# A change to a kernel

A Trainium2 kernel in raw Bass. Each change is traced through the code before it is run; then its result is given, and at the end why.

## The inputs

From the reference program:

~~~python
D_MODEL = 1024
BATCH = 1
SEQ = 256
DEPTH = 1
DEC_BATCH = 1
DEC_SEQ = 512
PAST_LEN = 128
MIX_WIDTH = D_MODEL
HG_HEADS = 4
HG_KEY_DIM = 128
HG_VAL_DIM = (MIX_WIDTH // 2) // HG_HEADS
HG_FWIDTH = HG_HEADS * HG_KEY_DIM
HG_WIDTH = HG_HEADS * HG_VAL_DIM
HG_CHUNK = 64
DA_HEADS = 4
DA_QK_DIM = 64
DA_VAL_DIM = 2 * DA_QK_DIM
DA_QK_WIDTH = DA_HEADS * 2 * DA_QK_DIM
DA_WIDTH = DA_HEADS * DA_VAL_DIM
ROT_DIM = DA_QK_DIM // 4
ROPE_THETA = 500000.0
Q_BLOCK = 128
N_EXPERTS = 16
CAPACITY_FACTOR = 2
D_FF = 2816
NORM_EPS = 1e-6
IN_WIDTHS = (HG_FWIDTH, HG_FWIDTH, HG_FWIDTH, HG_WIDTH, HG_WIDTH, DA_QK_WIDTH, DA_QK_WIDTH, DA_WIDTH)
IN_WIDTH = HG_FWIDTH * 3 + HG_WIDTH * 2 + DA_QK_WIDTH * 2 + DA_WIDTH
kernel_name = "hymba_hgrn2_diffattn_ec_moe_encoder"
_drawn_inputs = setup_inputs
def setup_inputs(seed: int = 0) -> dict:
    key = jax.random.key(seed)
    ks = jax.random.split(key, 20)
    def nrm(k, shape, scale):
        return jax.random.normal(k, shape, jnp.float32) * scale
    def gain(k, shape):
        return 1.0 + 0.02 * jax.random.normal(k, shape, jnp.float32)
    return {
        "x_prompt": nrm(ks[0], (BATCH, SEQ, D_MODEL), 1.0),
        "x_sample": nrm(ks[1], (DEC_BATCH, DEC_SEQ, D_MODEL), 1.0),
        "norm1_w": gain(ks[2], (DEPTH, D_MODEL)),
        "w_in": nrm(ks[3], (DEPTH, D_MODEL, IN_WIDTH), D_MODEL ** -0.5),
        "hg_lb_fwd": nrm(ks[4], (DEPTH + 1, HG_FWIDTH), 0.1),
        "hg_lb_bwd": nrm(ks[5], (DEPTH + 1, HG_FWIDTH), 0.1),
        "hg_norm_w": gain(ks[6], (DEPTH, HG_VAL_DIM)),
        "q_norm_w": gain(ks[7], (DEPTH, DA_QK_DIM)),
        "k_norm_w": gain(ks[8], (DEPTH, DA_QK_DIM)),
        "lambda_q1": nrm(ks[9], (DEPTH, DA_QK_DIM), 0.1),
        "lambda_k1": nrm(ks[10], (DEPTH, DA_QK_DIM), 0.1),
        "lambda_q2": nrm(ks[11], (DEPTH, DA_QK_DIM), 0.1),
        "lambda_k2": nrm(ks[12], (DEPTH, DA_QK_DIM), 0.1),
        "subln_w": gain(ks[13], (DEPTH, DA_VAL_DIM)),
        "w_out": nrm(ks[14], (DEPTH, MIX_WIDTH, D_MODEL), MIX_WIDTH ** -0.5),
        "norm2_w": gain(ks[15], (DEPTH, D_MODEL)),
        "router_w": nrm(ks[16], (DEPTH, D_MODEL, N_EXPERTS), D_MODEL ** -0.5),
        "w1": nrm(ks[17], (DEPTH, N_EXPERTS, D_MODEL, D_FF), D_MODEL ** -0.5),
        "w3": nrm(ks[18], (DEPTH, N_EXPERTS, D_MODEL, D_FF), D_MODEL ** -0.5),
        "w2": nrm(ks[19], (DEPTH, N_EXPERTS, D_FF, D_MODEL), D_FF ** -0.5),
    }
def setup_inputs(seed=0):
    import zlib
    import numpy as np
    out = dict(_drawn_inputs(seed))
    spreads = {}
    factors = {'hg_lb_fwd': 8.0,
     'hg_lb_bwd': 8.0,
     'hg_norm_w': 4.407,
     'q_norm_w': 3.783,
     'k_norm_w': 4.399,
     'lambda_q1': 5.688,
     'lambda_k1': 8.0,
     'subln_w': 3.867,
     'norm2_w': 4.108,
     'lambda_q2': 7.163,
     'lambda_k2': 8.0}
    for name, (base, spread) in spreads.items():
        noise = np.random.default_rng([zlib.crc32(name.encode()), seed]).standard_normal(out[name].shape)
        drawn = base * np.exp(spread * noise) if base else spread * noise
        out[name] = __import__('jax').numpy.asarray(drawn.astype(out[name].dtype))
    for name, factor in factors.items():
        out[name] = (out[name] * factor).astype(out[name].dtype)
    return out
~~~

## The kernel

This version passes the check below. Parts that the changes do not touch are left out, as marked.

~~~python
from contextlib import ExitStack
import numpy as np
import concourse.bass as bass
from concourse import mybir
F32 = mybir.dt.float32
F32R = mybir.dt.float32r
U32 = mybir.dt.uint32
U8 = mybir.dt.uint8
ALU = mybir.AluOpType
ACT = mybir.ActivationFunctionType
AX = mybir.AxisListType
P = 128
D = 1024
KT = D // P
PROMPT, SAMPLE = 256, 512
T = PROMPT + SAMPLE
TILES = T // P
PROMPT_TILES = PROMPT // P
HEADS = 4
# ... lines 20 to 27 left out
SAMPLE_TILES = 4
# ... lines 29 to 39 left out
STEPS = 1 + NL
GROUP = 2
PREPS = [(step, g * GROUP + i) for g in range(HEADS // GROUP) for step in range(STEPS + 1) for i in range(GROUP)]
LUS = [u for u in PREPS if u[0] < STEPS]
KEY_BUFS = 3
SPARSE = 8
PREP_AT = [3 * (i + 1) for i in range(SPARSE)] + [26 + i * 34 // 28 for i in range(len(PREPS) - SPARSE)]
LU_AT = [PREP_AT[PREPS.index(u)] for u in LUS]
PRODUCTS = {2: 0, 4: 384, 8: 576, 16: 672, 32: 720, 64: 744}
STAGES = 4
STATE_UNITS = [(0, 0), (1, 1), (0, 2), (1, 5), (0, 3), (1, 4), (0, 4), (1, 3)]
ATT_UNITS = TILES * HEADS
GLA_AT = 1
# ... lines 53 to 61 stand in the diff
EXPERTS = 16
GROUPS = [(0, SAMPLE_TILES), (SAMPLE_TILES, TILES)]
FF = 2816
FT = FF // P
CAP_P, CAP_S = 2 * PROMPT // EXPERTS, 2 * SAMPLE // EXPERTS
CAPS = [CAP_S, CAP_P]
WIDTHS = [SAMPLE, PROMPT]
SAMPLE_ROUNDS = CAP_S // 8
ROUNDS_DURING = 6
SLOTS = CAP_P + CAP_S
BLOCK_W = [1024, 1024, 768]
BLOCK_AT = [0, 1024, 2048]
BLOCK_KT = [[3, 3, 2], [3, 3, 2], [4, 4]]
# ... lines 75 to 84 left out
CHUNK = 3 * D
# ... lines 86 to 89 left out
def build(nc, x, norm1, w_in, lbf, lbb, hgw, qw, kw, lams, subw, w_out, norm2, rw, w1, w3, w2,
# ... lines 91 to 94 left out
    def sem(name):
        return perm.enter_context(nc.semaphore(name))
# ... lines 97 to 120 left out
    neg_max = sb(perm, "neg_max", [P, ATT_UNITS, 2])
    exp_sum = sb(perm, "exp_sum", [P, ATT_UNITS, 2])
    exp_r = sb(perm, "exp_r", [P, ATT_UNITS, 2])
# ... lines 124 to 126 left out
    raw_w = sb(left0, "raw_w", [P, KT, HC])
# ... lines 128 to 131 left out
    x_in = sb(first, "x_in", [P, TILES, D])
    x_scaled = sb(first, "x_scaled", [P, TILES, D])
    norm1_bc = sb(first, "norm1_bc", [P, D])
# ... lines 135 to 137 left out
    mixed = sb(mixed_stack, "mixed", [P, TILES, D])
# ... lines 139 to 146 left out
    before = ExitStack()
# ... lines 148 to 155 left out
    xh = sb(right, "x_high", [P, KT, T], F32R, "right")
    xlo = sb(right, "x_low", [P, KT, T], F32R, "right")
    wh, wl = [None, None], [None, None]
    for i in (1, 0):
        wh[i] = sb(right, f"w_high{i}", [P, KT, HC], F32R, "right")
        wl[i] = sb(right, f"w_low{i}", [P, KT, HC], F32R, "right")
# ... lines 162 to 168 left out
    wo_raw = [sb(att, f"wo_raw{i}", [P, D], side="right") for i in range(2)]
    sq_o = sb(att, "sq_o", [P, D], side="right")
# ... lines 171 to 175 left out
    woh, wol = [None] * KT, [None] * KT
    def w_out_parts(ks):
        for k in ks:
            woh[k] = sb(outp, f"wo_high{k}", [P, D], F32R)
        for k in ks:
            wol[k] = sb(outp, f"wo_low{k}", [P, D], F32R)
    w_out_parts(range(4))
    hg = [sb(outp, f"hg{i}", [P, HW]) for i in range(2)]
    w_out_parts(range(WO_EARLY, KT))
    x_again = [sb(outp, f"x_again{i}", [P, D]) for i in range(2)]
    mth = [sb(outp, f"mix_high{i}", [P, KT, P], F32R) for i in range(2)]
    mtl = [sb(outp, f"mix_low{i}", [P, KT, P], F32R) for i in range(2)]
    xtt = [sb(outp, "h_t0", [P, KT, P])]
    w_out_parts(range(4, WO_EARLY))
    xtt += [sb(outp, "h_t1", [P, KT, P])]
    norm2_bc = sb(outp, "norm2_bc", [P, D])
    norm2_t = sb(outp, "norm2_t", [P, KT])
    rw_sb = sb(outp, "router_w", [P, KT, EXPERTS])
# ... lines 194 to 210 left out
    xe = sb(moe, "xe", [SLOTS, D])
    xeh = sb(moe, "xe_high", [P, KT, SLOTS], F32R)
    xel = sb(moe, "xe_low", [P, KT, SLOTS], F32R)
    y_sb = sb(moe, "y_rows", [SLOTS, D])
# ... lines 215 to 217 left out
    pair = [perm.enter_context(nc.psum_tensor(f"pair{i}", [P, 1024], F32)) for i in range(4)]
    PA, PB, PC, PD = pair
# ... lines 220 to 278 left out
    pt_mm = sem("probs_transposed")
    pt_ev = sem("probs_t_evacuated")
    pv_mm = sem("pv_mm")
    ao_ev = sem("attention_out")
    go_mm = sem("gla_mm")
    go_ev = sem("gla_out")
    o_sq = sem("out_squares")
    o_red = sem("out_squares_used")
    g_sq = sem("gla_squares")
    g_red = sem("gla_squares_used")
    o_std = sem("out_std")
    o_v = sem("out_v")
    o_eps = sem("out_eps_squares")
# ... lines 292 to 297 stand in the diff
    mix_rdy = sem("mix_ready")
    mt_mm = sem("mix_transposed")
    mth_done = sem("mix_high_done")
    mtl_done = sem("mix_low_done")
    wo_mm = sem("wo_mm")
    h_done = sem("h_done")
    h_sq = sem("h_squares")
    h_out = [sem(f"h_out{t}") for t in range(TILES)]
    h_mean = sem("h_mean_squares")
    h_std = sem("h_std")
    h_rstd = sem("h_rstd")
    rw_done = sem("router_w_scaled")
    xt_done = sem("xt_done")
# ... lines 311 to 338 left out
    y_free = sem("y_rows_free")
    NCONST = 5
    def tile(t):
        return slice(t * P, (t + 1) * P)
    def mixes_to(i):
        return sum(1 for step, _ in LUS[:i + 1] if step > 0)
    def products_to(i):
        step, h = PREPS[i]
        return sum(1 for s, _ in PREPS[:PREPS.index((step - 1, h)) + 1] if 1 <= s < STEPS)
    def across(buf, h, m, t=None):
        at = buf[:, h, 0, :]
        t0, n = (0, T) if t is None else (t * P, P)
        return bass.AP(at.tensor, at.offset + t0, [list(at.ap[0]), [2 * m, n // (2 * m)], [T + m, 2], [1, m]])
# ... lines 352 to 357 stand in the diff
    PV, PT = PD[:, 0:512], PD[:, 512:1024]
    LOGITS = PC[:, 512:512 + EXPERTS]
    def mix_bank():
        return PC[:, :].rearrange("p (k n) -> p k n", k=KT)
    def h_bank(half):
        return PD[:, half * 512:(half + 1) * 512].rearrange("p (k n) -> p k n", k=4)
    def chunk_view(buf, c):
        k, n = (UP[c][3], BLOCK_W[UP[c][0]]) if c < len(UP) else (W2_KT[c - len(UP)], D)
        return buf[:, 0:k * n].rearrange("p (k n) -> p k n", k=k)
    def chunk_size(c):
        return UP[c][3] * BLOCK_W[UP[c][0]] if c < len(UP) else W2_KT[c - len(UP)] * D
    def load_piece(sp, hc):
        c0 = COLUMNS[hc] * HC
# ... lines 371 to 379 left out
    def load_chunk(sp, e, c, ahead=0):
        if c < len(UP):
            b, m, k0, n = UP[c]
            src = (w1, w3)[m].rearrange("e d n -> (e d) n")[bass.ds(e * D + (ahead * D + k0 * P), n * P),
# ... lines 384 to 391 left out
    def _(sp):
        with nc.allow_non_contiguous_dma(reason="small constants in a transposed layout"):
            for i, t in enumerate(ORDER):
# ... lines 395 to 398 left out
                if i == SAMPLE_TILES - 1:
# ... lines 400 to 432 left out
                    q = (n - 8) // 3
                    piece, half = divmod(q, 2)
                    rows = qk_d[bass.ds((piece // 2 * HEADS + piece % 2 * 2) * P, 2 * P), half * 3 * P:(half + 1) * 3 * P]
                    sp.wait_ge(qk_ev, q + 1)
                    sp.dma_start(rows.rearrange("(j p) n -> p j n", p=P),
                                 qk_raw[q % QK_BUFS][:, :, :].rearrange("p t n -> p (t n)").rearrange("p (j n) -> p j n", j=2)
                                 ).then_inc(qk_out[q % QK_BUFS], 16)
            sp.wait_ge(tm_mm, TM_UNITS)
            sp.dma_start(v_tm[:, :, :], tm_d[:, 0:HW].rearrange("(t p) n -> p t n", p=P)).then_inc(v_in, 16)
            for i in range(STAGES):
                sp.wait_ge(stage_out[i], 16 * ((TM_UNITS - QK_UNITS) // STAGES))
            load_values(sp, 0)
            load_heads(sp, 1)
# ... lines 446 to 452 stand in the diff
            sp.wait_ge(kd_t, len(STATE_UNITS))
            for i in range(2):
                sp.dma_start(hg[i][:, :], tm_d[tile(ORDER[i]), HW:2 * HW]).then_inc(hg_in[i], 16)
            for k in range(2, WO_EARLY + 1):
                load_w_out(k)
            sp.wait_ge(go_mm, TILES)
            for i in range(2):
                sp.dma_start(x_again[i][:, :], x[tile(ORDER[i]), :]).then_inc(xa_in[i], 16)
            for k in range(WO_EARLY + 1, KT):
                load_w_out(k)
            sp.wait_ge(sc_mm, ATT_UNITS)
            sp.dma_start(norm2_bc[:, :], norm2.partition_broadcast(P)).then_inc(norm2_in, 16)
            sp.dma_start(rw_sb[:, :, :], rw.rearrange("(k p) e -> p k e", p=P)).then_inc(norm2_in, 16)
# ... lines 466 to 471 left out
            for t in range(TILES):
# ... lines 473 to 477 left out
                sp.dma_start(out[tile(ORDER[t]), :], mixed[:, t, :]).then_inc(h_out[t], 16)
                if t + 2 < TILES:
                    sp.dma_start(x_again[t % 2][:, :], x[tile(ORDER[t + 2]), :]).then_inc(xa_in[t % 2], 16)
                if t >= 1:
                    sp.wait_ge(xt_done, t)
                    sp.dma_start(xt_d[tile(ORDER[t - 1]), :], mixed[:, t - 1, :]).then_inc(xt_out, 16)
            sp.wait_ge(xt_done, TILES)
            sp.dma_start(xt_d[tile(ORDER[TILES - 1]), :], mixed[:, TILES - 1, :]).then_inc(xt_out, 16)
# ... lines 486 to 499 left out
    def _(pe):
# ... lines 501 to 505 left out
        def transpose_x(i):
# ... lines 507 to 509 left out
            for k in range(KT):
                mm = pe.transpose(pair[2 + i % 2][:, tile(k)], x_scaled[:, ORDER[i], tile(k)], ident[:, :])
            mm.then_inc(x_t, 1)
        def feature_major(u, part):
            hc = u // 2
            d0, d1, x0, x1, tiles = ((0, SAMPLE, PROMPT, T, SAMPLE_TILES), (512, 512 + PROMPT, 0, PROMPT, TILES))[part]
            cols = slice((u % 2) * P, (u % 2 + 1) * P)
# ... lines 517 to 526 left out
            for k in range(KT):
                mm = split_mm(pair[u % 2][:, d0:d1], wh[hc % 2][:, k, cols], wl[hc % 2][:, k, cols],
                              xh[:, k, x0:x1], xlo[:, k, x0:x1], k == 0, k == KT - 1)
            if part == 1:
                mm.then_inc(fm_mm, 1)
        for i in range(SAMPLE_TILES):
            transpose_x(i)
        for u in range(2):
            feature_major(u, 0)
            if u == 0:
                transpose_x(SAMPLE_TILES)
                transpose_x(SAMPLE_TILES + 1)
# ... lines 539 to 543 left out
        def token_major(n):
# ... lines 545 to 550 left out
            for k in range(KT):
                mm = split_mm(dst, xh[:, k, tile(t)], xlo[:, k, tile(t)], wh[hc % 2][:, k, :],
                              wl[hc % 2][:, k, :], k == 0, k == KT - 1)
# ... lines 554 to 607 left out
        def hgrn_out(i):
            t = ORDER[i]
            if i >= 1:
                pe.wait_ge(go_ev, i)
# ... lines 612 to 623 left out
        def scores(a):
            i, h = divmod(a, HEADS)
            n = KEY_TILES[i] * P
            g = 0 if i < SAMPLE_TILES else 1
# ... lines 628 to 633 left out
            for c in range(2):
                rows = slice(c * QK_DIM, (c + 1) * QK_DIM)
# ... lines 636 to 647 left out
        def values(a):
# ... lines 649 to 652 left out
            if a == SAMPLE_TILES * HEADS:
                pe.wait_ge(av_in[1], 16)
            if h == 0 and i >= 1:
                pe.wait_ge(ao_ev, i)
# ... lines 657 to 660 left out
        def transpose_mix(t):
            pe.wait_ge(mix_rdy, t + 1)
            if t == 0:
                pe.wait_ge(go_ev, TILES)
# ... lines 665 to 668 left out
            for k in range(KT):
                mm = pe.transpose(PC[:, tile(k)], mixed[:, t, tile(k)], ident[:, :])
            mm.then_inc(mt_mm, 1)
        def transpose_h(t):
            pe.wait_ge(h_done, t + 1)
            if t == 0:
                pe.wait_ge(pt_ev, ATT_UNITS)
                pe.wait_ge(ao_ev, TILES)
# ... lines 677 to 679 left out
            if t == SAMPLE_TILES:
                pe.wait_ge(top_v[0], 1)
            for k in range(KT):
                mm = pe.transpose(PD[:, tile(k)], mixed[:, t, tile(k)], ident[:, :])
            mm.then_inc(ht_mm, 1)
        def logits(t):
# ... lines 686 to 692 left out
            for k in range(KT):
                mm = pe.matmul(LOGITS, xtt[t % 2][:, k, :], rw_sb[:, k, :], start=k == 0, stop=k == KT - 1)
            mm.then_inc(lg_mm, 1)
        def transpose_affinity(g):
            t0, t1 = GROUPS[g]
            pe.wait_ge(rt_ready, g + 1)
            for t in range(t0, t1):
                mm = pe.transpose(PD[0:EXPERTS, tile(t - t0)], aff[:, t, :], ident[:, :])
            mm.then_inc(rt_t, 1)
        def w_out_step(t, k):
            if k == 0:
                pe.wait_ge(mtl_done, t + 1)
                if t == 0:
                    pe.wait_ge(ex_done, ATT_UNITS)
# ... lines 707 to 713 stand in the diff
                logits(t - 1)
            if t + 1 < TILES and k == 5:
                transpose_mix(t + 1)
            if t == SAMPLE_TILES and k == 6:
                transpose_affinity(0)
            for half in range(2):
                cols = slice(half * 512, (half + 1) * 512)
                mm = split_mm(pair[t % 2][:, cols], mth[t % 2][:, k, :], mtl[t % 2][:, k, :],
                              woh[k][:, cols], wol[k][:, cols], k == 0, k == KT - 1)
            if k == KT - 1:
                mm.then_inc(wo_mm, 1)
        for a in range(ATT_UNITS + 3):
            if a < ATT_UNITS:
                scores(a)
            if 0 <= a - GLA_AT < len(STATE_UNITS):
                transpose_kdec(a - GLA_AT)
            if 2 <= a < ATT_UNITS + 2:
                transpose_probs(a - 2)
            if 0 <= a - GLA_AT - 1 < len(STATE_UNITS):
                updates(a - GLA_AT - 1)
            if 0 <= a - OUT_AT < TILES:
                hgrn_out(a - OUT_AT)
            if a == MIX_AT:
                transpose_mix(0)
            if a > MIX_AT:
                for k in range(2 * (a - MIX_AT - 1), 2 * (a - MIX_AT)):
                    w_out_step(0, k)
# ... lines 741 to 747 stand in the diff
        transpose_h(TILES - 1)
        logits(TILES - 1)
        transpose_affinity(1)
        pe.wait_ge(slots_v, 3)
        pe.transpose(PB[0:CAP_S, 0:16], slot_token[0][:, :], ident[0:EXPERTS, 0:EXPERTS])
        pe.transpose(PB[0:SLOTS, 16:32], slot_token[1][:, :], ident[0:EXPERTS, 0:EXPERTS])
        pe.transpose(PB[0:SLOTS, 32:48], slot_gate[:, :], ident[0:EXPERTS, 0:EXPERTS])
        pe.transpose(PB[0:CAP_S, 48:64], top[0][:, :], ident[0:EXPERTS, 0:EXPERTS]).then_inc(slots_t, 1)
        TB = (PC[:, 0:512], PC[:, 512:1024])
        def transpose_rows(j, value):
            if j == 0:
                pe.wait_ge(xe_in, value)
            for k in range(4):
# ... lines 761 to 766 left out
        def expert(e, last):
            for c in range(CHUNKS):
                pe.wait_ge(cl_done, e * CHUNKS + (c + 1))
                hi, lo = chunk_view(ch[c % SPLIT], c), chunk_view(cl[c % SPLIT], c)
                if c < len(UP):
# ... lines 772 to 778 left out
                    for k in range(n):
                        for c0 in range(0, BLOCK_W[b], 512):
                            cols = slice(c0, min(c0 + 512, BLOCK_W[b]))
                            mm = split_mm((PA, PB)[m][0:SLOTS, cols], xeh[:, k0 + k, :], xel[:, k0 + k, :],
                                          hi[:, k, cols], lo[:, k, cols], k0 + k == 0, k0 + k == KT - 1)
                else:
# ... lines 785 to 795 left out
                    for k, half in order:
                        kk = W2_AT[j] + k
                        cols = slice(half * 512, (half + 1) * 512)
                        mm = split_mm(PD[0:SLOTS, cols], hid_h[:, kk, :], hid_l[:, kk, :],
                                      hi[:, k, cols], lo[:, k, cols], kk == 0, kk == FT - 1)
# ... lines 801 to 819 left out
    def _(act):
# ... lines 821 to 825 left out
        def squares(i):
            t = ORDER[i]
            act.wait_ge(x_tile_in[t], 16)
            act.activation(x_scaled[:, t, :], x_in[:, t, :], ACT.Square, accum_out=stat1[:, i:i + 1]).then_inc(x_sq, 1)
# ... lines 830 to 832 left out
        def x_high(i):
            act.wait_ge(x_t, i + 1)
            act.activation(xh[:, :, tile(ORDER[i])], pair[2 + i % 2][:, :].rearrange("p (k n) -> p k n", k=KT),
# ... lines 836 to 871 left out
        def evacuate_projection(n):
            act.wait_ge(tm_mm, n + 1)
            src = PC[:, (n % 2) * 512:(n % 2) * 512 + HC]
            if n < QK_UNITS:
# ... lines 876 to 881 left out
                act.activation(sq[n % 2][:, :], src, ACT.Square).then_inc(sq_full, 1)
# ... lines 883 to 892 left out
        def qk_root(q):
            piece, half = divmod(q, 2)
            own = (slice(None), slice(3 * half, 3 * half + 3), slice(4 * piece, 4 * piece + 4))
# ... lines 896 to 913 left out
                high_part(FM_PIECES + 1 + n // TILES)
            if n in LU_AT:
                mix_keys(LU_AT.index(n))
            evacuate_projection(n)
            if n >= 4 and (n - 4) % 3 == 0 and (n - 4) // 3 < QK_HALVES:
                qk_root((n - 4) // 3)
            if n >= 7 and (n - 7) % 3 == 0 and (n - 7) // 3 < QK_HALVES:
                evacuate_qk((n - 7) // 3)
        def evac_kdec(w):
            act.wait_ge(kd_t, w + 1)
            if w >= KDEC_BUFS:
                act.wait_ge(u_mm, w - KDEC_BUFS + 1)
            act.activation(kdec_tm[w % KDEC_BUFS][:, :], KDEC, ACT.Copy).then_inc(kd_ev, 1)
# ... lines 927 to 937 stand in the diff
            n = KEY_TILES[a // HEADS] * P
            act.wait_ge(mx_done, a + 1)
            if a >= PROBS:
                act.wait_ge(pt_mm, a - PROBS + 1)
            for c in range(2):
                ins = act.activation(probs[a % PROBS][:, c, 0:n], scores_of(a)[:, c * 512:c * 512 + n], ACT.Exp,
                                     bias=neg_max[:, a, c:c + 1], accum_out=exp_sum[:, a, c:c + 1])
            ins.then_inc(ex_done, 1)
        def evac_probs(a):
            n = KEY_TILES[a // HEADS] * P
            act.wait_ge(pt_mm, a + 1)
            if a >= 2:
                act.wait_ge(pv_mm, a - 1)
            act.activation(probs_t[a % 2][:, 0:n], PT[:, 0:n], ACT.Copy).then_inc(pt_ev, 1)
        def w_out_high(k):
            act.wait_ge(wo_in[k % 2], 16 * (k // 2 + 1))
            act.wait_ge(kd_t, len(STATE_UNITS))
            act.activation(woh[k][:, :], wo_raw[k % 2][:, :], ACT.Copy).then_inc(woh_done, 1)
        def mix_high(t):
            act.wait_ge(mt_mm, t + 1)
            if t >= 2:
                act.wait_ge(wo_mm, t - 1)
            for i in range(2):
                ins = act.activation(mth[t % 2][:, 4 * i:4 * i + 4, :], mix_bank()[:, 4 * i:4 * i + 4, :], ACT.Copy,
                                     scale=norm_w[:, i:i + 1])
            ins.then_inc(mth_done, 1)
        for a in range(ATT_UNITS + 4):
# ... lines 965 to 972 stand in the diff
                evac_probs(a - 2)
            if 0 <= a - GLA_AT < len(STATE_UNITS):
                evac_kdec(a - GLA_AT)
            if 0 <= a - OUT_AT < TILES:
# ... lines 977 to 988 stand in the diff
        act.activation(head_rstd[:, 4:6, :], head_ss[:, 4:6, :], ACT.Sqrt).then_inc(o_std, 1)
        def h_squares(t):
            act.wait_ge(h_done, t + 1)
            act.activation(pair[t % 2][:, :], mixed[:, t, :], ACT.Square, accum_out=stat2[:, t:t + 1]).then_inc(h_sq, 1)
        def h_first_half(t):
            act.wait_ge(ht_mm, t + 1)
            if t >= 2:
                act.wait_ge(lg_mm, t - 1)
            act.activation(xtt[t % 2][:, 0:4, :], h_bank(0), ACT.Copy).then_inc(ht_a, 1)
        def h_both_halves(t):
            act.wait_ge(ht_mm, t + 1)
            act.wait_ge(lg_mm, t - 1)
            for half, done in enumerate((ht_a, ht_v)):
                act.activation(xtt[t % 2][:, 4 * half:4 * half + 4, :], h_bank(half), ACT.Copy).then_inc(done, 1)
# ... lines 1003 to 1015 left out
        for t in range(TILES):
            h_squares(t)
            if t in (SAMPLE_TILES - 1, SAMPLE_TILES):
# ... lines 1019 to 1022 left out
            if t in (SAMPLE_TILES - 1, TILES - 1):
                exp_table()
            logits(t)
            if t == SAMPLE_TILES - 1:
# ... lines 1027 to 1040 left out
        def expert(e, last):
            for cc in range(2, CHUNKS + 2):
# ... lines 1043 to 1058 left out
                if c == CHUNKS - 1:
# ... lines 1060 to 1064 left out
                    for half in range(2):
                        cols = slice(half * 512, (half + 1) * 512)
                        if last and half == 1:
                            act.wait_ge(used, e * CHUNKS + (CHUNKS + SPLIT))
                        ins = act.activation(y_sb[:, cols], PD[0:SLOTS, cols], ACT.Copy, scale=gates[:, bass.ds(e, 1)])
                        if last or half == 1:
                            ins.then_inc(y_ev, 1)
# ... lines 1072 to 1082 left out
    def _(dve):
        def low_part(hc):
            dve.wait_ge(wh_done, hc + 1)
            dve.tensor_tensor(wl[hc % 2][:, :, :], raw_w[:, :, :], wh[hc % 2][:, :, :].bitcast(F32),
                              ALU.subtract).then_inc(wl_done, 1)
        def mean_and_rstd(g):
            two = slice(2 * g, 2 * g + 2)
            dve.wait_ge(x_sq, 2 * g + 2)
            dve.tensor_scalar(stat1[:, two], stat1[:, two], 1.0 / D, EPS, ALU.mult, ALU.add).then_inc(x_mean, 1)
# ... lines 1092 to 1094 left out
        def scale(i):
            t = ORDER[i]
            dve.scalar_tensor_tensor(out=x_scaled[:, t, :], in0=x_in[:, t, :], scalar=rstd1[:, i:i + 1],
                                     in1=norm1_bc[:, :], op0=ALU.mult, op1=ALU.mult).then_inc(xs_ready, 1)
        def x_low(i):
            dve.wait_ge(xh_done, i + 1)
            dve.tensor_tensor(xlo[:, :, tile(ORDER[i])], pair[2 + i % 2][:, :].rearrange("p (k n) -> p k n", k=KT),
                              xh[:, :, tile(ORDER[i])].bitcast(F32), ALU.subtract).then_inc(xl_done, 1)
# ... lines 1103 to 1122 left out
        for i in range(2):
            dve.tensor_tensor(lam_p[:, i, :], lam4[:, 2 * i, :], lam4[:, 2 * i + 1, :], ALU.mult).then_inc(setup_v, 1)
# ... lines 1125 to 1128 left out
        for r in range(2):
            ins = dve.tensor_tensor(lb_raw[:, :, r, :], lb_raw[:, :, r, :], lb_max[:, :, :], ALU.subtract)
        ins.then_inc(setup_v, 1)
        dve.wait_ge(setup_a, 2)
        dve.tensor_tensor(neg_lam[:, :], lam_s[:, 1:2], lam_s[:, 0:1], ALU.subtract).then_inc(setup_v, 1)
# ... lines 1134 to 1137 left out
        dve.tensor_scalar(qk_w[:, 0, :], qk_w[:, 0, :], QK_DIM ** -0.5, None, ALU.mult).then_inc(setup_v, 1)
        dve.wait_ge(setup_v, 10)
        dve.tensor_tensor(lb[:, :, :], lb_raw[:, :, 0, :], lb_max[:, :, :], ALU.mult).then_inc(setup_v, 1)
        dve.wait_ge(setup_v, 11)
        dve.tensor_scalar(one_minus_lb[:, :, :], lb[:, :, :], -1.0, 1.0, ALU.mult, ALU.add).then_inc(setup_v, 1)
        dve.wait_ge(setup_v, 12)
        dve.wait_ge(x_t, TILES)
        for u in range(FM_UNITS):
# ... lines 1146 to 1148 left out
            if u < HEADS:
                for d0, d1, p0 in ((PROMPT, T, 0), (0, PROMPT, 512)):
                    ins = dve.scalar_tensor_tensor(out=q_fm[:, u, d0:d1], in0=pair[u % 2][:, p0:p0 + d1 - d0],
                                                   scalar=float(P) ** -0.5, in1=q_sig[u % 2][:, d0:d1],
                                                   op0=ALU.mult, op1=ALU.mult)
                ins.then_inc(q_done, 1)
            else:
# ... lines 1156 to 1158 left out
                dve.tensor_scalar(forget, forget, one_minus_lb[:, d, h:h + 1], lb[:, d, h:h + 1],
                                  ALU.mult, ALU.add).then_inc(f_done, 1)
                dve.wait_ge(f_done, hd + 1)
                dve.tensor_scalar(keys[:, h, d, :], forget, -1.0, 1.0, ALU.mult, ALU.add).then_inc(k_done, 1)
# ... lines 1163 to 1170 left out
        def double_products(h, m):
# ... lines 1172 to 1174 left out
            dve.tensor_tensor(dst, v[:, :, :, 0], v[:, :, :, 1], ALU.mult).then_inc(prod_done, 1)
        def widen_keys(h, m):
            first, second = blocks(keys[:, h, 0, :], m)[0], blocks(keys[:, h, 1, :], m)[1]
            dve.tensor_tensor(first, first, block_products(h, 1, m)[1], ALU.mult)
            return dve.tensor_tensor(second, second, block_products(h, 0, m)[0], ALU.mult)
        def widen_queries(h, m):
# ... lines 1181 to 1184 left out
            return dve.tensor_tensor(own, own, factor, ALU.mult)
        def prepare(i):
# ... lines 1187 to 1191 left out
            if step == 0:
# ... lines 1193 to 1196 left out
                ins = dve.tensor_tensor(key_mix[lu % KEY_BUFS][:, :], keys[:, h, 0, :], keys[:, h, 1, :], ALU.add)
            elif step == 1:
                dve.wait_ge(f_done, 8)
                ins = widen_keys(h, 1)
            elif step == 2:
                q_even, q_odd = blocks(q_fm[:, h, :], 1)
                b_odd, f_even = blocks(gate[:, h, 0, :], 1)[1], blocks(gate[:, h, 1, :], 1)[0]
                dve.tensor_tensor(b_odd, b_odd, q_odd, ALU.mult)
                dve.tensor_tensor(f_even, f_even, q_even, ALU.mult)
                g, q = gate[:, h, 0, :], q_fm[:, h, :]
                f = products[:, h % GROUP, 0, :]
                ins = dve.tensor_tensor(bass.AP(g.tensor, g.offset, [list(g.ap[0]), [T + 1, 2], [2, T // 2]]),
                                        bass.AP(q.tensor, q.offset, [list(q.ap[0]), [1, 2], [2, T // 2]]),
                                        bass.AP(f.tensor, f.offset + PRODUCTS[2], [list(f.ap[0]), [T, 2], [1, T // 2]]),
                                        ALU.mult)
            else:
                m = 1 << (step - 2)
                widen_keys(h, m)
                ins = widen_queries(h, m)
            ins.then_inc(prep_done, 1)
            if 1 <= step < STEPS:
                double_products(h, 1 << (step - 1))
        def merge(i):
# ... lines 1220 to 1225 left out
            if step == 0:
                mask = ident[:, :].unsqueeze(1).unsqueeze(1).to_broadcast([P, 2, 3, P])
                ins = dve.tensor_tensor(dst, src, mask, ALU.mult)
            else:
                mask = masks[:, NL - step, :].unsqueeze(1).unsqueeze(1).to_broadcast([P, 2, 3, P])
                ins = dve.copy_predicated(dst, mask, src)
            ins.then_inc(lu_ev, 1)
# ... lines 1233 to 1237 left out
        def qk_slice(q):
            piece, half = divmod(q, 2)
            return slice(3 * half, 3 * half + 3), slice(4 * piece, 4 * piece + 4)
        def qk_mean(q):
            t, g = qk_slice(q)
            dve.wait_ge(sq_used, 3 * q + 3)
            dve.tensor_scalar(qk_ss[:, t, g], qk_ss[:, t, g], 1.0 / QK_DIM, EPS, ALU.mult, ALU.add).then_inc(qk_ms, 1)
        def qk_norm(q):
# ... lines 1246 to 1250 left out
            dve.tensor_tensor(rows, rows, qk_rstd[:, t, g].unsqueeze(3).to_broadcast([P, 3, 4, QK_DIM]), ALU.mult).then_inc(qk_v, 1)
            dve.wait_ge(qk_v, 4 * q + 2)
            flat = qk_raw[q % QK_BUFS][:, :, :].rearrange("p t (g n) -> p (t g) n", n=QK_DIM)
            dve.tensor_tensor(flat, flat, qk_w[:, q // 4, :].unsqueeze(1).to_broadcast([P, 12, QK_DIM]), ALU.mult).then_inc(qk_v, 1)
# ... lines 1255 to 1258 left out
            for r, (a, b) in enumerate(((x1, c_b), (x2, s_b), (x2, c_b), (x1, s_b))):
                ins = dve.tensor_tensor(rope_t[:, r, :, :, :], a, b, ALU.mult)
            ins.then_inc(qk_v, 1)
            dve.wait_ge(qk_v, 4 * q + 4)
            dve.tensor_tensor(x1, rope_t[:, 0, :, :, :], rope_t[:, 1, :, :, :], ALU.subtract)
            dve.tensor_tensor(x2, rope_t[:, 2, :, :, :], rope_t[:, 3, :, :, :], ALU.add).then_inc(qk_rdy, 1)
        dve.wait_ge(head_norms_in, 32)
        dve.tensor_scalar(norm_w[:, 1:2], norm_w[:, 1:2], 1.0 - LAM_INIT, None, ALU.mult)
# ... lines 1267 to 1282 left out
        def state(w):
# ... lines 1284 to 1293 left out
            for h in range(HEADS):
                ins = dve.scalar_tensor_tensor(out=states[:, w, tile(h)], in0=states[:, old, tile(h)],
                                               scalar=chunk_decay[:, h, 1 - d, t:t + 1], in1=src[:, tile(h)],
                                               op0=ALU.mult, op1=ALU.add)
            ins.then_inc(s_done, 1)
# ... lines 1299 to 1303 left out
        def difference(a):
# ... lines 1305 to 1308 left out
            dve.scalar_tensor_tensor(out=exp_r[:, a, 1:2], in0=exp_sum[:, a, 0:1], scalar=neg_lam[:, 0:1],
                                     in1=exp_r[:, a, 0:1], op0=ALU.mult, op1=ALU.mult).then_inc(pd_v, 1)
            dve.wait_ge(pd_v, 2 * a + 2)
            dve.scalar_tensor_tensor(out=probs[a % PROBS][:, 0, 0:n], in0=probs[a % PROBS][:, 1, 0:n], scalar=exp_r[:, a, 1:2],
                                     in1=probs[a % PROBS][:, 0, 0:n], op0=ALU.mult, op1=ALU.add).then_inc(pd_rdy, 1)
        def mean_squares(group):
            tiles = (slice(0, 4), slice(4, 6))[group]
            n = tiles.stop - tiles.start
            sums = exp_sum[:, tiles.start * HEADS:tiles.stop * HEADS, 0].rearrange("p (t h) -> p t h", h=HEADS)
            dve.wait_ge(o_red, tiles.stop)
            dve.wait_ge(g_red, tiles.stop)
            dve.scalar_tensor_tensor(out=eps_sq[:, tiles, :], in0=sums, scalar=EPS, in1=sums,
                                     op0=ALU.mult, op1=ALU.mult).then_inc(o_eps, 1)
            dve.tensor_scalar(head_ss[:, tiles, 0:4], head_ss[:, tiles, 0:4], 1.0 / P, EPS, ALU.mult, ALU.add)
            dve.wait_ge(o_eps, group + 1)
            dve.scalar_tensor_tensor(out=head_ss[:, tiles, 4:8], in0=head_ss[:, tiles, 4:8], scalar=1.0 / P,
                                     in1=eps_sq[:, tiles, :], op0=ALU.mult, op1=ALU.add).then_inc(o_v, 1)
# ... lines 1326 to 1329 left out
        def mix(t):
            dve.wait_ge(hg_in[t % 2], 16 * (t // 2 + 1))
            for h in range(HEADS):
                dve.scalar_tensor_tensor(out=mixed[:, t, tile(h)], in0=mixed[:, t, tile(h)], scalar=head_rstd[:, t, h:h + 1],
                                         in1=hg[t % 2][:, tile(h)], op0=ALU.mult, op1=ALU.mult)
            o = mixed[:, t, 512:1024].rearrange("p (g n) -> p g n", n=P)
            dve.tensor_tensor(o, o, head_rstd[:, t, 4:8].unsqueeze(2).to_broadcast([P, 4, P]), ALU.mult).then_inc(mix_rdy, 1)
        def mix_low(t):
            dve.wait_ge(mth_done, t + 1)
            for i in range(2):
                own = slice(4 * i, 4 * i + 4)
                ins = dve.scalar_tensor_tensor(out=mtl[t % 2][:, own, :], in0=mix_bank()[:, own, :], scalar=norm_w[:, i:i + 1],
                                               in1=mth[t % 2][:, own, :].bitcast(F32), op0=ALU.mult, op1=ALU.subtract)
# ... lines 1343 to 1349 stand in the diff
                              AX.X, ALU.add).then_inc(o_red, 1)
        for a in range(ATT_UNITS + 4):
            if a < ATT_UNITS:
                score_max(a)
            if 1 <= a <= ATT_UNITS:
                difference(a - 1)
            if 0 <= a - GLA_AT - 1 < len(STATE_UNITS):
                state(a - GLA_AT - 1)
            if 0 <= a - OUT_AT - 2 < TILES:
                i = a - OUT_AT - 2
# ... lines 1360 to 1380 stand in the diff
        dve.wait_ge(norm2_in, 48)
        dve.tensor_tensor(rw_sb[:, :, :], rw_sb[:, :, :], norm2_t[:, :].unsqueeze(2).to_broadcast([P, KT, EXPERTS]),
                          ALU.mult).then_inc(rw_done, 1)
        dve.memset(slot_gate[:, :], 0.0)
        dve.memset(slot_token[1][:, :], 0.0).then_inc(slots_v, 1)
        def residual(t):
            dve.wait_ge(wo_mm, t + 1)
            dve.wait_ge(xa_in[t % 2], 16 * (t // 2 + 1))
            dve.tensor_tensor(mixed[:, t, :], pair[t % 2][:, :], x_again[t % 2][:, :], ALU.add).then_inc(h_done, 1)
        def h_second_half(t):
            dve.wait_ge(ht_mm, t + 1)
            if t >= 2:
                dve.wait_ge(lg_mm, t - 1)
            dve.tensor_copy(xtt[t % 2][:, 4:8, :], h_bank(1)).then_inc(ht_v, 1)
        def h_mean_square(t):
            dve.wait_ge(h_sq, t + 1)
            dve.tensor_scalar(stat2[:, t:t + 1], stat2[:, t:t + 1], 1.0 / D, EPS, ALU.mult, ALU.add).then_inc(h_mean, 1)
# ... lines 1398 to 1400 left out
        def moe_rows(t):
# ... lines 1402 to 1404 left out
            dve.scalar_tensor_tensor(out=mixed[:, t, :], in0=mixed[:, t, :], scalar=rstd2[:, t:t + 1],
                                     in1=norm2_bc[:, :], op0=ALU.mult, op1=ALU.mult).then_inc(xt_done, 1)
        def router_logits(g):
# ... lines 1408 to 1412 left out
            dve.tensor_tensor(own, own, lmax[:, t0:t1].unsqueeze(2).to_broadcast([P, t1 - t0, EXPERTS]),
                              ALU.subtract).then_inc(rt_v, 1)
            dve.wait_ge(rt_v, 7 * g + 2)
            dve.wait_ge(h_rstd, t1)
            dve.tensor_tensor(own, own, rstd2[:, t0:t1].unsqueeze(2).to_broadcast([P, t1 - t0, EXPERTS]),
                              ALU.mult).then_inc(rt_v, 1)
        def router_affinity(g):
# ... lines 1420 to 1425 left out
            dve.tensor_tensor(aff[:, t0:t1, :], lexp[:, t0:t1, :],
                              lsum[:, t0:t1].unsqueeze(2).to_broadcast([P, t1 - t0, EXPERTS]), ALU.mult).then_inc(rt_ready, 1)
# ... lines 1428 to 1434 left out
        def top_tokens(g, r):
            cols = slice(8 * r, 8 * r + 8)
            dve.wait_ge(top_v[g], 3 * r + 2)
            dve.max_index(top_i[g][:, cols], top[g][:, cols], aff_t[g][r % 2][:, :]).then_inc(top_v[g], 1)
            dve.match_replace(aff_t[g][(r + 1) % 2][:, :], top[g][:, cols], aff_t[g][r % 2][:, :], -2.0).then_inc(top_v[g], 1)
# ... lines 1440 to 1442 left out
        mix(2)
        mix_low(1)
        for t in range(SAMPLE_TILES):
            residual(t)
            if t < SAMPLE_TILES - 1:
# ... lines 1448 to 1450 left out
            if t == SAMPLE_TILES - 1:
                router_logits(0)
                router_affinity(0)
            if t + 3 < TILES:
                mix(t + 3)
            if t + 2 < TILES:
                mix_low(t + 2)
            moe_rows(t)
        t = SAMPLE_TILES
# ... lines 1460 to 1497 left out
        for half in range(2):
            for rows, col in ((slice(0, CAP_S), 0), (slice(CAP_S, SLOTS), 16)):
                ins = dve.tensor_scalar(token_last[rows, half:half + 1], PB[rows, col + EXPERTS - 1:col + EXPERTS],
                                        2.0, float(half), ALU.mult, ALU.add)
        ins.then_inc(route_done, 1)
        TB = (PC[:, 0:512], PC[:, 512:1024])
        def rows_low(j, value):
            dve.wait_ge(th_done, value)
            dve.tensor_tensor(xel[:, 4 * j:4 * j + 4, :], TB[j][:, 0:4 * SLOTS].rearrange("p (k n) -> p k n", k=4),
                              xeh[:, 4 * j:4 * j + 4, :].bitcast(F32), ALU.subtract).then_inc(tl_done, 1)
        def chunk_low(e, c):
            n = chunk_size(c % CHUNKS)
            dve.wait_ge(ch_done, e * CHUNKS + (c + 1))
            dve.tensor_tensor(cl[c % SPLIT][:, 0:n], ring[c % RING][:, 0:n], ch[c % SPLIT][:, 0:n].bitcast(F32),
                              ALU.subtract).then_inc(cl_done, 1)
        def expert(e, last):
            for cc in range(2, CHUNKS + 2):
# ... lines 1515 to 1517 left out
                if c < len(UP) and c == LAST[UP[c][0], 1]:
# ... lines 1519 to 1522 left out
                    dve.tensor_tensor(own, PB[0:SLOTS, 0:BLOCK_W[b]], own, ALU.mult).then_inc(hid_done, 1)
                if c in HID_AT:
# ... lines 1525 to 1527 left out
                    dve.tensor_tensor(hid_l[:, k0:k0 + n, :], TB[g][:, 0:n * SLOTS].rearrange("p (k n) -> p k n", k=n),
                                      hid_h[:, k0:k0 + n, :].bitcast(F32), ALU.subtract).then_inc(tl_done, 1)
                if not last and c in XE_AT:
                    rows_low(XE_AT[c], e * T_PER_EXPERT + (3 + 2 * NB + XE_AT[c]))
        dve.wait_ge(early_low, 1)
        dve.sem_inc(cl_done, 1)
        dve.wait_ge(route_done, 4)
        dve.sem_inc(hid_done, 1)
        rows_low(0, 1)
        rows_low(1, 2)
        chunk_low(0, 1)
        with dve.Fori(0, EXPERTS - 1) as e:
            expert(e, False)
        expert(EXPERTS - 1, True)
    @block.gpsimd
    def _(pool):
        def gather(e):
# ... lines 1545 to 1570 stand in the diff
        pool.wait_ge(route_done, 2)
        pool.sem_inc(y_free, 1)
        pool.wait_ge(xt_out, 16 * TILES)
        gather(0)
        for e in range(EXPERTS):
            if e + 1 < EXPERTS:
                pool.wait_ge(t_mm, e * T_PER_EXPERT + 2)
                gather(e + 1)
            pool.wait_ge(y_ev, e + 2)
            if e + 1 < EXPERTS:
                pool.indirect_dma_start(out=out, out_offset=bass.IndirectOffsetOnAxis(ap=token[:, e:e + 1], axis=0),
                                        in_=y_sb[:, :], in_offset=None, bounds_check=T - 1,
                                        compute_op=ALU.add).then_inc(y_out, 16)
                pool.wait_ge(y_out, 16 * (e + 1))
# ... lines 1585 to 1587 left out
        for half in range(2):
            cols = slice(half * 512, (half + 1) * 512)
            pool.wait_ge(y_ev, EXPERTS + 1 + half)
            pool.indirect_dma_start(out=halves, out_offset=bass.IndirectOffsetOnAxis(ap=token_last[:, half:half + 1], axis=0),
                                    in_=y_sb[:, cols], in_offset=None, bounds_check=2 * T - 1,
# ... lines 1593 to 1607 left out
def kernel(**inputs):
# ... lines 1609 to 1627 left out
    out = nc.dram_tensor("y", (T, D), F32, kind="ExternalOutput").ap()
    tm_d = nc.dram_tensor("projected", (T, 5 * HW), F32).ap()
    qk_d = nc.dram_tensor("queries_and_keys", (2 * HEADS * P, T), F32).ap()
    xt_d = nc.dram_tensor("moe_rows", (T, D), F32).ap()
# ... lines 1632 to 1634 left out
~~~

## The check

Each version is built for the chip and then run in the instruction-level simulator with its race detector on. The run must end, and the outputs must be finite and agree with the reference within bounds. A version can fail by a data race, a semaphore race, a deadlock, NaN or inf, wrong values, a read of memory that it has not written, or a refusal by the build. The simulator fills memory that was never written with NaN and refuses most reads of bytes that still belong to an earlier tile. The race detector takes semaphore waits and drains, with what follows from them, as order. Queue order serves between TensorE's matmuls and transposes, except in the row-tile case below; on another engine it does not order a compute instruction's write after an earlier compute instruction's read, whatever the distance. It also counts as data races, when nothing orders them, two engines on one PSUM bank and 32-partition quadrant, reads included; two matmuls from different row tiles of one tiling mode into one bank and quadrant; and two Pool instructions in which different Q7 cores both read or both write the same 16 partitions, the cores being counted from each operand's start partition. A wait on an engine's compute instruction covers its earlier compute instructions. Most reads of SBUF or PSUM bytes last written under another tensor's name are refused, padding included.

## Change 1, to the kernel above

~~~diff
--- before.py
+++ after.py
@@ -53,9 +53,11 @@
 OUT_AT = 11
 WO_EARLY = 5
 WO_AT = 10
-WO_LATE_AT = {18: 5, 20: 6, 22: 7}
+WO_LATE_AT = {18: (5,), 25: (6, 7)}
+WO_PARTS = 4
 NORM_AT = 20
-MIX_AT = 24
+ROOT_AT = ATT_UNITS
+MIX_AT = 25
 WO_LOW_AT = 19
 PROBS = 3
 KDEC_BUFS = 2
@@ -292,6 +294,7 @@
     wo_in = [sem(f"wo_in{i}") for i in range(2)]
     woh_done = sem("wo_high_done")
     wol_done = sem("wo_low_done")
+    wol_late = sem("wo_low_late_done")
     xa_in = [sem(f"x_again_in{i}") for i in range(2)]
     hg_in = [sem(f"hg_in{i}") for i in range(2)]
     mix_v = sem("mix_v")
@@ -352,6 +355,8 @@
     def split_slot_free(hc):
         old = hc - 2
         return (fm_mm, 2 * old + 2) if old < FM_PIECES else (tm_mm, TILES * (old - FM_PIECES + 1))
+    def low_part_of(k):
+        return (wol_done, k + 1) if k < WO_EARLY else (wol_late, k - WO_EARLY + 1)
     def scores_of(a):
         return pair[a % 2]
     KDEC, GLA = PC[:, 0:512], PC[:, 512:1024]
@@ -446,7 +451,7 @@
             load_values(sp, 1)
             def load_w_out(k):
                 if k >= 2:
-                    sp.wait_ge(wol_done, k - 1)
+                    sp.wait_ge(*low_part_of(k - 2))
                 sp.dma_start(wo_raw[k % 2][:, :], w_out[tile(k), :]).then_inc(wo_in[k % 2], 16)
             load_w_out(0)
             load_w_out(1)
@@ -707,7 +712,7 @@
                 if t >= 2:
                     pe.wait_ge(h_sq, t - 1)
             if t == 0:
-                pe.wait_ge(wol_done, k + 1)
+                pe.wait_ge(*low_part_of(k))
             if t >= 1 and k == 1:
                 transpose_h(t - 1)
             if t >= 1 and k == 3:
@@ -741,7 +746,7 @@
             if a >= 3:
                 values(a - 3)
         for t in range(TILES):
-            for k in range(4 if t == 0 else 0, KT):
+            for k in range(2 if t == 0 else 0, KT):
                 w_out_step(t, k)
         pe.wait_ge(wo_mm, TILES)
         pe.sem_inc(used, SPLIT)
@@ -927,11 +932,16 @@
         def evac_gla(i):
             act.wait_ge(go_mm, i + 1)
             act.activation(mixed[:, i, 0:512], GLA, ACT.Copy).then_inc(go_ev, 1)
+            if i >= 1:
+                act.wait_ge(g_red, i)
+            act.wait_ge(go_ev, i + 1)
+            act.activation(sq_o[:, 0:512], mixed[:, i, 0:512], ACT.Square).then_inc(g_sq, 1)
         def evac_attention(i):
             act.wait_ge(pv_mm, HEADS * (i + 1))
             act.activation(mixed[:, i, 512:1024], PV, ACT.Copy).then_inc(ao_ev, 1)
         def attention_squares(i):
-            act.wait_ge(o_red, i)
+            if i >= 1:
+                act.wait_ge(o_red, i)
             act.wait_ge(ao_ev, i + 1)
             act.activation(sq_o[:, 512:1024], mixed[:, i, 512:1024], ACT.Square).then_inc(o_sq, 1)
         def exponentials(a):
@@ -965,8 +975,7 @@
             done = (a - 3) // HEADS - 1 if a >= HEADS + 3 and (a - 3) % HEADS == 0 else None
             if done is not None:
                 evac_attention(done)
-                if done >= SAMPLE_TILES - 1:
-                    attention_squares(done)
+                attention_squares(done)
             if a < ATT_UNITS:
                 exponentials(a)
             if 2 <= a < ATT_UNITS + 2:
@@ -977,12 +986,12 @@
                 evac_gla(a - OUT_AT)
             if 0 <= a - WO_AT < WO_EARLY:
                 w_out_high(a - WO_AT)
-            if a in WO_LATE_AT:
+            for k in WO_LATE_AT.get(a, ()):
                 act.wait_ge(go_mm, TILES)
-                w_out_high(WO_LATE_AT[a])
-            if a == MIX_AT + 1:
+                w_out_high(k)
+            if a == MIX_AT:
                 mix_high(0)
-            if a == NORM_AT:
+            if a == ROOT_AT:
                 act.wait_ge(o_v, 1)
                 act.activation(head_rstd[:, 0:4, :], head_ss[:, 0:4, :], ACT.Sqrt).then_inc(o_std, 1)
         act.wait_ge(o_v, 3)
@@ -1343,7 +1352,7 @@
             ins.then_inc(mtl_done, 1)
         def w_out_low(k):
             dve.wait_ge(woh_done, k + 1)
-            dve.tensor_tensor(wol[k][:, :], wo_raw[k % 2][:, :], woh[k][:, :].bitcast(F32), ALU.subtract).then_inc(wol_done, 1)
+            dve.tensor_tensor(wol[k][:, :], wo_raw[k % 2][:, :], woh[k][:, :].bitcast(F32), ALU.subtract).then_inc(wol_late, 1)
         def attention_reduce(i):
             dve.wait_ge(o_sq, i + 1)
             dve.tensor_reduce(head_ss[:, i, 4:8], sq_o[:, 512:1024].rearrange("p (g n) -> p g n", n=P),
@@ -1360,21 +1369,20 @@
                 dve.wait_ge(g_sq, i + 1)
                 dve.tensor_reduce(head_ss[:, i, 0:4], sq_o[:, 0:512].rearrange("p (g n) -> p g n", n=P),
                                   AX.X, ALU.add).then_inc(g_red, 1)
-            if a >= 2 * HEADS and a % HEADS == 0:
+            if a >= 2 * HEADS and a % HEADS == 0 and a < ATT_UNITS:
                 attention_reduce(a // HEADS - 2)
             if a == NORM_AT:
                 mean_squares(0)
-            if a == NORM_AT + 1:
+            if a == WO_LOW_AT:
+                w_out_low(WO_EARLY)
+            if a == ROOT_AT:
                 reciprocal_std(slice(0, 4), 0)
                 mix(0)
-            if a == NORM_AT + 2:
-                mix(1)
-            if a == WO_LOW_AT:
-                w_out_low(WO_EARLY)
-            if a == MIX_AT + 1:
-                mix_low(0)
-                w_out_low(WO_EARLY + 1)
-                w_out_low(WO_EARLY + 2)
+        w_out_low(WO_EARLY + 1)
+        mix_low(0)
+        w_out_low(WO_EARLY + 2)
+        mix(1)
+        attention_reduce(TILES - 2)
         attention_reduce(TILES - 1)
         mean_squares(1)
         reciprocal_std(slice(4, 6), 1)
@@ -1545,26 +1553,14 @@
             pool.indirect_dma_start(out=xe[:, :], out_offset=None, in_=xt_d,
                                     in_offset=bass.IndirectOffsetOnAxis(ap=token[:, e:e + 1], axis=0),
                                     bounds_check=T - 1).then_inc(xe_in, 16)
-        def gla_squares(i):
-            pool.wait_ge(go_ev, i + 1)
-            if i >= 1:
-                pool.wait_ge(g_red, i)
-            pool.tensor_tensor(sq_o[:, 0:512], mixed[:, i, 0:512], mixed[:, i, 0:512], ALU.mult).then_inc(g_sq, 1)
-        def attention_squares(i):
-            pool.wait_ge(ao_ev, i + 1)
-            if i >= 1:
-                pool.wait_ge(o_red, i)
-            pool.tensor_tensor(sq_o[:, 512:1024], mixed[:, i, 512:1024], mixed[:, i, 512:1024], ALU.mult).then_inc(o_sq, 1)
         def w_out_low(k):
             pool.wait_ge(woh_done, k + 1)
-            pool.tensor_tensor(wol[k][:, :], wo_raw[k % 2][:, :], woh[k][:, :].bitcast(F32), ALU.subtract).then_inc(wol_done, 1)
-        for a in range(ATT_UNITS + 4):
-            if 0 <= a - OUT_AT < TILES:
-                gla_squares(a - OUT_AT)
-            if 0 <= a - WO_AT < WO_EARLY:
-                w_out_low(a - WO_AT)
-            if a >= HEADS + 3 and (a - 3) % HEADS == 0 and (a - 3) // HEADS < SAMPLE_TILES:
-                attention_squares((a - 3) // HEADS - 1)
+            for i in range(WO_PARTS):
+                cols = slice(i * D // WO_PARTS, (i + 1) * D // WO_PARTS)
+                ins = pool.tensor_tensor(wol[k][:, cols], wo_raw[k % 2][:, cols], woh[k][:, cols].bitcast(F32), ALU.subtract)
+            ins.then_inc(wol_done, 1)
+        for k in range(WO_EARLY):
+            w_out_low(k)
         n = chunk_size(0)
         pool.wait_ge(ch_done, 1)
         pool.tensor_tensor(cl[0][:, 0:n], ring[0][:, 0:n], ch[0][:, 0:n].bitcast(F32), ALU.subtract).then_inc(early_low, 1)
~~~

### Trace

1. Hunks in order.
 - Constants: `WO_LATE_AT` becomes `{18: (5,), 25: (6, 7)}`; `WO_PARTS = 4`, `ROOT_AT = 24`, `MIX_AT = 25` instead of 24.
 - New semaphore `wol_late` and helper `low_part_of(k)`: `wol_done` for k below 5, `wol_late` for 5 to 7.
 - SP `load_w_out` and PE `w_out_step` wait through the helper; PE's tail loop starts at k=2.
 - ACT: `evac_gla` also squares into `sq_o[:, 0:512]` (`g_sq`); `attention_squares` runs for every tile (`o_sq`).
 - ACT: `w_out_high(6)` and `(7)` move to a=25, `mix_high(0)` runs at 25, the first Sqrt at 24.
 - DVE: `w_out_low` increments `wol_late`; reductions, normalisation, mixes and late low parts are reordered around the loop end.
 - Pool: both squares functions go; `w_out_low` runs k=0..4 in four column parts.

2. Counts of `wol_done` and `wol_late`. Pool increments `wol_done` once per k, on the last part, so it ends at 5. DVE calls `w_out_low(5)`, `(6)`, `(7)`, so `wol_late` ends at 3. PE waits `wol_done` 1..5, then `wol_late` 1..3. SP for k=2..6 waits `wol_done` 1..5 (`low_part_of(0..4)`), and for k=7 `wol_late` 1. Each semaphore has a single incrementing engine, so no wait can be met by a mixture. Another wait on `wol_done` for 6 or more would starve, but no printed line has one; several SP and ACT lines are left out.

3. Pool parts. Does the increment on only the fourth part cover the first three? The parts are columns 0:256, 256:512, 512:768, 768:1024, written and read on one engine, all from partition 0, so each Q7 core stays on its own partitions. By the check's rule, a wait on an engine's compute instruction covers its earlier compute instructions. SBUF operands only, so the PSUM prohibition for Pool is not touched. Reload of `wo_raw[0]` for k=2 waits `wol_done` 1, after all four reads.

4. Pool lost waits. The old loop made Pool wait `go_ev`, `g_red`, `ao_ev` and `o_red` before some low parts. Could writes into `wol[2]` now come before a former tenant's last use? Pool waits `woh_done` 3, incremented by ACT at a=12. In that iteration `evac_gla(1)` precedes `w_out_high(2)` and contains `act.wait_ge(g_red, i)` with i=1. The old Pool at a=12 also knew `g_red` 1. At a=13 and 14 the same holds with 2 and 3. At a=10, ACT has already passed `evac_attention(0)` from a=7, which replaces the old `ao_ev` wait. The knowledge is inherited through `woh_done`. The later `cl[0]` write still waits `ch_done` 1.

5. Squares on ACT, data side. `evac_gla(i)` copies GLA to `mixed[:, i, 0:512]` with `go_ev`, then `act.wait_ge(go_ev, i + 1)`, so its own read-after-write is ordered. Overwriting `sq_o[:, 0:512]` waits `g_red` i, that is, the reduction of the previous tile. `attention_squares(i)` waits `o_red` i and `ao_ev` i+1; the halves 0:512 and 512:1024 do not overlap. The first writes of `sq_o` have the same semaphore cover (`go_ev` 1, `ao_ev` 1) as Pool had. In-place `mix(t)` on DVE follows reductions that waited `g_sq` and `o_sq`, so the ACT reads are finished.

6. Do the new ACT waits on `g_red` make a cycle? ACT a=12 waits `g_red` 1. DVE gives it at a=13 (`a - OUT_AT - 2` = 0), after `score_max(13)` and `difference(12)`. `difference(12)` needs `exponentials(12)`, which ACT issues earlier in a=12. `score_max(13)` needs PE `scores(13)`, first in PE a=13. PE a=12 must end first: `hgrn_out(1)` waits `go_ev` 1 (ACT a=11), and `values(9)` needs probabilities evacuated by ACT a=11. Hence no loop.
 Middle trip: ACT a=15 runs `evac_attention(2)` at its start, before `evac_gla(4)`. PE a=15 `values(12)` waits `ao_ev` 3, already given before ACT blocks on `g_red` 4, while DVE a=16 needs PE a=16. This resolves too.
 Last: ACT a=16, `g_red` 5, from DVE a=17; PE a=16 has `hgrn_out(5)` waiting `go_ev` 5 from ACT a=15.

7. The `o_red` waits. `done` runs 0..5 at ACT a=7, 11, 15, 19, 23, 27. DVE reduces tiles 0..3 at a=8, 12, 16, 20; `a < ATT_UNITS` drops a=24, and 4 and 5 follow the loop. ACT at a=11 waits 1 (DVE a=8), at 15 waits 2 (DVE 12), at 19 waits 3 (DVE 16), at 23 waits 4 (DVE 20). ACT at 27 waits 5, from `attention_reduce(4)` after the DVE loop, which needs only `o_sq` 5 from ACT a=23. No reduction is lost or doubled.

8. Late weights. ACT a=18 runs `w_out_high(5)` after `go_mm` 6 (PE a=16), with its load behind `wol_done` 4. DVE a=19 runs `w_out_low(5)`, `wol_late` 1, which releases load 7; load 6 needs `wol_done` 5. ACT a=25 then copies 6 and 7 on counts `wo_in[0]` 64 and `wo_in[1]` 64. Neither needs anything DVE does after a=19.

9. The square root and mix. DVE a=20 `mean_squares(0)` waits `o_red` 4 and `g_red` 4; both are earlier or in that iteration, and it gives `o_v` 1. ACT a=24 waits `o_v` 1 and gives `o_std`. DVE a=24 runs `difference(23)`, then `reciprocal_std`, then `mix(0)`. ACT a=24 must first evacuate probs 22, which needs DVE a=23 only. The body of `reciprocal_std` is left out, but its calls and order against `mean_squares` are kept, so the `act.wait_ge(o_v, 3)` numbering is unaltered.

10. The tail. PE a=25: `transpose_probs(23)`, `transpose_mix(0)` on `mix_rdy` 1 and `go_ev` 6 into PC, then `values(22)`. ACT a=25: `evac_probs(23)`, `w_out_high(6)`, `(7)`, `mix_high(0)`. DVE after its loop: `w_out_low(6)`, `mix_low(0)`, `w_out_low(7)`, `mix(1)`, reductions 4 and 5. PE a=26: `w_out_step(0, 0)` waits `mtl_done` 1, supplied by `mix_low(0)`, which precedes any DVE wait on tile 5. Then `values(23)` completes `pv_mm` 24, ACT a=27 evacuates and squares tile 5, and DVE finishes `attention_reduce(5)`. The question was whether DVE waits for `o_sq` 6 before giving `mtl_done`; its order says it does not.

11. PE tail range. With MIX_AT=25 only a=26 exceeds it, giving `range(0, 2)`: k=0 and 1. The tail begins at 2, so all eight k values accumulate once, `start` at k=0 and `stop` at k=7. At k=5 `transpose_mix(1)` needs `mix_rdy` 2, and `mix(1)` is issued before the tile-5 reduction. PA is free by `ex_done` 24, PC by `go_ev` 6. `mix_low` reads PC after `mth_done`, so ACT and DVE do not read that bank at once; the Trainium skill's PSUM page counts even read against read as a collision.

12. Operands and values. ACT Square from SBUF to SBUF in FP32 is legal. Squaring by activation instead of multiplication alters at most small rounding. No tensor is added and memory is unchanged.

13. Weighing. The riskiest new dependency is ACT blocking on DVE's `g_red` inside the attention pipeline; it closes because `exponentials(a)` precedes `evac_gla` and DVE's a+1 needs only work already released. The riskiest reuse, `sq_o`, is closed by `act.wait_ge(g_red, i)` and `act.wait_ge(o_red, i)`. What remains is an unseen wait on `wol_done` or an unseen tenancy. The forecast is a pass.

Verdict before the run: it passes the check (chance of passing: 80 in 100).

### Result

The version passed the check. It also gave the right result on a Trainium2 chip.

## Why change 1 passed

A near version failed with a semaphore race:

~~~text
SemaphoreRace: DVE (I-7148) increments semaphore 188:wo_low_done from 5 to 6 and is not ordered after SP (I-237)'s wait for it >= 5, which can be met by Pool (I-7712) (incremented it to 5) and also by this update: on hardware the wait may pass after either.
~~~

From that version to this one:

~~~diff
--- before.py
+++ after.py
@@ -295,4 +295,5 @@
     woh_done = sem("wo_high_done")
     wol_done = sem("wo_low_done")
+    wol_late = sem("wo_low_late_done")
     xa_in = [sem(f"x_again_in{i}") for i in range(2)]
     hg_in = [sem(f"hg_in{i}") for i in range(2)]
@@ -355,4 +356,6 @@
         old = hc - 2
         return (fm_mm, 2 * old + 2) if old < FM_PIECES else (tm_mm, TILES * (old - FM_PIECES + 1))
+    def low_part_of(k):
+        return (wol_done, k + 1) if k < WO_EARLY else (wol_late, k - WO_EARLY + 1)
     def scores_of(a):
         return pair[a % 2]
@@ -449,5 +452,5 @@
             def load_w_out(k):
                 if k >= 2:
-                    sp.wait_ge(wol_done, k - 1)
+                    sp.wait_ge(*low_part_of(k - 2))
                 sp.dma_start(wo_raw[k % 2][:, :], w_out[tile(k), :]).then_inc(wo_in[k % 2], 16)
             load_w_out(0)
@@ -710,5 +713,5 @@
                     pe.wait_ge(h_sq, t - 1)
             if t == 0:
-                pe.wait_ge(wol_done, k + 1)
+                pe.wait_ge(*low_part_of(k))
             if t >= 1 and k == 1:
                 transpose_h(t - 1)
@@ -1350,5 +1353,5 @@
         def w_out_low(k):
             dve.wait_ge(woh_done, k + 1)
-            dve.tensor_tensor(wol[k][:, :], wo_raw[k % 2][:, :], woh[k][:, :].bitcast(F32), ALU.subtract).then_inc(wol_done, 1)
+            dve.tensor_tensor(wol[k][:, :], wo_raw[k % 2][:, :], woh[k][:, :].bitcast(F32), ALU.subtract).then_inc(wol_late, 1)
         def attention_reduce(i):
             dve.wait_ge(o_sq, i + 1)
~~~

The easiest place to break is the count on `wol_done`. Pool computes low parts 0 to 4 and DVE 5 to 7. DVE's low part 5 waits `woh_done` 6, which rests on load 5, and that load waits only for `wol_done` 4. So DVE can finish while Pool is still in `w_out_low(4)`.

In the near version both engines increment `wol_done`. SP's wait for 5, which guards reload 6 into `wo_raw[0]`, could then be met by Pool's four increments plus DVE's. `wo_raw[0]` would be overwritten while Pool reads it (not run). The message names this: DVE's increment, SP's wait for 5, Pool's fifth increment. The rule behind the message: an increment that a wait did not count, but that can also meet it, must be ordered after that wait or after the increments that the wait counted.

The kernel before the change also shared the counter. Likely protection there: Pool issued `gla_squares(4)` at a=15 after `w_out_low(4)` at a=14, and DVE waited for `g_sq` 5 at a=17, before its `w_out_low(5)` at a=19. Moving the squares to ACT removes that path.

This version gives DVE's increments to `wol_late`, and `low_part_of(k)` sends SP and PE to `wol_done` for k below 5 and to `wol_late` otherwise. Each counter has one printed incrementing engine.

The trace in hindsight. The forecast was right. Step 2 decided it: "Each semaphore has a single incrementing engine, so no wait can be met by a mixture". It does not mention that the old order ran through Pool's `g_sq`; step 4 looks only at waits Pool lost, not at the order others got from Pool.
Step 8's "Neither needs anything DVE does after a=19" holds for the copies' own waits alone: the copies queue on ACT behind `act.wait_ge(o_v, 1)` at a=24, met by `mean_squares(0)` at DVE a=20. Likewise step 7's "which needs only `o_sq` 5 from ACT a=23" leaves out that `attention_reduce(4)` queues on DVE behind `mix_low(0)` and `w_out_low(7)`, which wait for ACT a=25. No cycle follows.
The result settles step 2's doubt about an unseen `wol_done` wait for 6 or more, and step 13's about tenancy, for the simulator's check. Steps 4 and 9 rested partly on left-out lines: the `cl[0]` tenancy and the body of `reciprocal_std`.

To carry over. When work moves off an engine, check whether its semaphore also ordered that engine's increments before another engine's on a shared counter; if so, recheck every wait that the two engines' increments can meet.
